# Filler matmuls on the tensor engine while a stage's first units wait for their normalised input

A Trainium2 kernel in raw Bass, reviewed for correctness before it was run.

## The reference

~~~python
import math
import jax
import jax.numpy as jnp
from jax import lax
import numpy as np
import jax, jax.numpy as jnp
D_MODEL = 1024
BATCH = 1
SEQ = 512
DEPTH = 2
N_MIXERS = 2
POOL_WINDOWS = (2, 4, 8, 16)
N_POOL_GROUPS = len(POOL_WINDOWS)
POOL_GROUP_DIM = D_MODEL // N_POOL_GROUPS
HEAD_DIM = 64
N_HEADS = D_MODEL // HEAD_DIM
DIL_CONFIGS = ((128, 1), (512, 4), (2048, 16))
N_DIL_GROUPS = len(DIL_CONFIGS)
ATTN_WIDTH = N_HEADS * HEAD_DIM
QKV_WIDTH = N_DIL_GROUPS * 3 * ATTN_WIDTH
D_FF = 2816
MACARON_WEIGHT = 0.5
ALPHA = (2.0 * DEPTH) ** 0.25
BETA = (8.0 * DEPTH) ** -0.25
LN_EPS = 1e-5
MASK_VALUE = -1e30
def _alibi_slopes():
    n = N_DIL_GROUPS * N_HEADS
    s = 2.0 ** (-8.0 * np.arange(1, n + 1) / n)
    return s.reshape(N_DIL_GROUPS, N_HEADS).astype(np.float32)
def _layer_norm(x, g, b):
    x32 = x.astype(jnp.float32)
    mu = jnp.mean(x32, axis=-1, keepdims=True)
    var = jnp.mean(jnp.square(x32 - mu), axis=-1, keepdims=True)
    y = (x32 - mu) * lax.rsqrt(var + LN_EPS)
    return (y * g.astype(jnp.float32) + b.astype(jnp.float32)).astype(x.dtype)
def _swiglu(x, w_gate, w_up, w_down):
    return (jax.nn.silu(x @ w_gate) * (x @ w_up)) @ w_down
def _pool_mixer(x, w_in, w_group, scale, w_out):
    B, S, _ = x.shape
    u = (x @ w_in).reshape(B, S, N_POOL_GROUPS, POOL_GROUP_DIM).astype(jnp.float32)
    csum = jnp.concatenate([jnp.zeros_like(u[:, :1]), jnp.cumsum(u, axis=1)], axis=1)
    half = jnp.asarray([w // 2 for w in POOL_WINDOWS], dtype=jnp.int32)
    t = jnp.arange(S, dtype=jnp.int32)[:, None]
    lo = jnp.clip(t - half[None, :], 0, S)
    hi = jnp.clip(t + half[None, :], 0, S)
    gidx = jnp.arange(N_POOL_GROUPS)[None, :]
    win_sum = csum[:, hi, gidx] - csum[:, lo, gidx]
    mean = win_sum / (hi - lo).astype(jnp.float32)[None, :, :, None]
    mixed = (mean - u).astype(x.dtype)
    y = jnp.einsum('bsgc,gce->bsge', mixed, w_group).reshape(B, S, D_MODEL) * scale
    return y @ w_out
def _dilated_group(q, k, v, window, dilation, slopes):
    B, S, H, E = q.shape
    d = dilation
    L = S // d
    R = window // (2 * d)
    W = R
    nb = -(-L // W)
    Lp = nb * W
    def to_sub(a):
        return a.reshape(B, L, d, H, E).transpose(0, 2, 3, 1, 4)
    qs = jnp.pad(to_sub(q), ((0, 0),) * 3 + ((0, Lp - L), (0, 0))).reshape(B, d, H, nb, W, E)
    def windows(a):
        ap = jnp.pad(to_sub(a), ((0, 0),) * 3 + ((W, W + Lp - L), (0, 0)))
        ap = ap.reshape(B, d, H, nb + 2, W, E)
        return jnp.concatenate([ap[:, :, :, :-2], ap[:, :, :, 1:-1], ap[:, :, :, 2:]], axis=4)
    kw = windows(k)
    vw = windows(v)
    a_idx = jnp.arange(W)
    c_idx = jnp.arange(3 * W)
    n_idx = jnp.arange(nb)
    rel = c_idx[None, :] - W - a_idx[:, None]
    j = (n_idx[:, None, None] - 1) * W + c_idx[None, None, :]
    valid = (jnp.abs(rel)[None] <= R) & (j >= 0) & (j < L)
    dist = (d * jnp.abs(rel)).astype(jnp.float32)
    bias = -slopes[:, None, None] * dist[None]
    scores = jnp.einsum('bdhnqe,bdhnke->bdhnqk', qs.astype(jnp.float32),
                        kw.astype(jnp.float32)) * (E ** -0.5) + bias[:, None]
    scores = jnp.where(valid, scores, MASK_VALUE)
    lse = jax.nn.logsumexp(scores, axis=-1)
    p = jnp.exp(scores - lse[..., None])
    o = jnp.einsum('bdhnqk,bdhnke->bdhnqe', p, vw.astype(jnp.float32))
    o = o.reshape(B, d, H, Lp, E)[:, :, :, :L].transpose(0, 3, 1, 2, 4).reshape(B, S, H, E)
    lse = lse.reshape(B, d, H, Lp)[..., :L].transpose(0, 3, 1, 2).reshape(B, S, H)
    return o, lse
def _dilated_attention_mixer(x, w_qkv, w_out):
    B, S, _ = x.shape
    qkv = (x @ w_qkv).reshape(B, S, N_DIL_GROUPS, 3, N_HEADS, HEAD_DIM)
    slopes = jnp.asarray(_alibi_slopes())
    outs, lses = [], []
    for g, (window, dil) in enumerate(DIL_CONFIGS):
        o, l = _dilated_group(qkv[:, :, g, 0], qkv[:, :, g, 1], qkv[:, :, g, 2],
                              window, dil, slopes[g])
        outs.append(o)
        lses.append(l)
    wts = jax.nn.softmax(jnp.stack(lses), axis=0)
    o = jnp.sum(wts[..., None] * jnp.stack(outs), axis=0)
    return o.reshape(B, S, ATTN_WIDTH).astype(x.dtype) @ w_out
def first_inputs(seed: int = 0) -> dict:
    key = jax.random.key(seed)
    ks = jax.random.split(key, 16)
    n_pool = (DEPTH + 1) // 2
    n_attn = DEPTH // 2
    f32 = jnp.float32
    def nrm(k, shape, scale):
        return jax.random.normal(k, shape, f32) * scale
    return {
        "x": jax.random.normal(ks[0], (BATCH, SEQ, D_MODEL), f32),
        "ffn1_w_gate": nrm(ks[1], (DEPTH, D_MODEL, D_FF), D_MODEL ** -0.5),
        "ffn1_w_up": nrm(ks[2], (DEPTH, D_MODEL, D_FF), D_MODEL ** -0.5),
        "ffn1_w_down": nrm(ks[3], (DEPTH, D_FF, D_MODEL), BETA * D_FF ** -0.5),
        "ffn2_w_gate": nrm(ks[4], (DEPTH, D_MODEL, D_FF), D_MODEL ** -0.5),
        "ffn2_w_up": nrm(ks[5], (DEPTH, D_MODEL, D_FF), D_MODEL ** -0.5),
        "ffn2_w_down": nrm(ks[6], (DEPTH, D_FF, D_MODEL), BETA * D_FF ** -0.5),
        "ln_gain": 1.0 + nrm(ks[7], (DEPTH, 3, D_MODEL), 0.02),
        "ln_bias": nrm(ks[8], (DEPTH, 3, D_MODEL), 0.02),
        "pool_w_in": nrm(ks[9], (n_pool, D_MODEL, D_MODEL), D_MODEL ** -0.5),
        "pool_w_group": nrm(ks[10], (n_pool, N_POOL_GROUPS, POOL_GROUP_DIM, POOL_GROUP_DIM),
                            POOL_GROUP_DIM ** -0.5),
        "pool_scale": 1.0 + nrm(ks[11], (n_pool, D_MODEL), 0.1),
        "pool_w_out": nrm(ks[12], (n_pool, D_MODEL, D_MODEL), BETA * D_MODEL ** -0.5),
        "attn_w_qkv": nrm(ks[13], (n_attn, D_MODEL, QKV_WIDTH), D_MODEL ** -0.5),
        "attn_w_out": nrm(ks[14], (n_attn, ATTN_WIDTH, D_MODEL), BETA * ATTN_WIDTH ** -0.5),
    }
def first_block(x, ffn1_w_gate, ffn1_w_up, ffn1_w_down, ffn2_w_gate, ffn2_w_up, ffn2_w_down,
              ln_gain, ln_bias, pool_w_in, pool_w_group, pool_scale, pool_w_out,
              attn_w_qkv, attn_w_out):
    for i in range(DEPTH):
        h = _swiglu(x, ffn1_w_gate[i], ffn1_w_up[i], ffn1_w_down[i])
        x = _layer_norm(ALPHA * x + MACARON_WEIGHT * h, ln_gain[i, 0], ln_bias[i, 0])
        if i % N_MIXERS == 0:
            p = i // N_MIXERS
            m = _pool_mixer(x, pool_w_in[p], pool_w_group[p], pool_scale[p], pool_w_out[p])
        else:
            a = i // N_MIXERS
            m = _dilated_attention_mixer(x, attn_w_qkv[a], attn_w_out[a])
        x = _layer_norm(ALPHA * x + m, ln_gain[i, 1], ln_bias[i, 1])
        h = _swiglu(x, ffn2_w_gate[i], ffn2_w_up[i], ffn2_w_down[i])
        x = _layer_norm(ALPHA * x + MACARON_WEIGHT * h, ln_gain[i, 2], ln_bias[i, 2])
    return x
N_A = DEPTH // 2
N_B = DEPTH - N_A
N_META = 16
A_EXPAND = 128
A_HEADS = D_MODEL // A_EXPAND
A_DV = D_MODEL // A_HEADS
A_CHUNK = 64
B_HEADS = 16
B_HDIM = D_MODEL // B_HEADS
Q_BLOCK = 128
FG_BIAS_INIT = 2.0
D_FF_2 = ((8 * D_MODEL // 3 + 63) // 64) * 64
CONV_W = 3
EPS = 1e-6
def rmsnorm(x, g):
    xf = x.astype(jnp.float32)
    y = xf * lax.rsqrt(jnp.mean(xf * xf, axis=-1, keepdims=True) + EPS)
    return (y * g.astype(jnp.float32)).astype(x.dtype)
def causal_dwconv(u, w):
    C = u.shape[-1]
    return lax.conv_general_dilated(
        u, w[:, None, :].astype(u.dtype), window_strides=(1,),
        padding=[(CONV_W - 1, 0)], dimension_numbers=("NWC", "WIO", "NWC"),
        feature_group_count=C)
def conv_ffn(x, w_up, conv_w, w_down):
    u = causal_dwconv(x @ w_up, conv_w)
    gate, val = jnp.split(u, 2, axis=-1)
    return (jax.nn.silu(gate) * val) @ w_down
def gla_chunks(q, k, v, logf, s0):
    b = jnp.cumsum(logf, axis=3)
    b_last = b[..., -1:, :]
    q_in = q * jnp.exp(b)
    k_in = k * jnp.exp(-b)
    k_out = k * jnp.exp(b_last - b)
    C = q.shape[3]
    causal = jnp.tril(jnp.ones((C, C), dtype=bool))
    attn = jnp.where(causal, jnp.einsum("bhnck,bhnsk->bhncs", q_in, k_in), 0.0)
    o_intra = jnp.einsum("bhncs,bhnsv->bhncv", attn, v)
    dS = jnp.einsum("bhnck,bhncv->bhnkv", k_out, v)
    decay = jnp.exp(b_last[..., 0, :])
    def step(S, inp):
        d, ds = inp
        return d[..., :, None] * S + ds, S
    S_fin, S_in = lax.scan(step, s0, (jnp.moveaxis(decay, 2, 0), jnp.moveaxis(dS, 2, 0)))
    S_in = jnp.moveaxis(S_in, 0, 2)
    o_inter = jnp.einsum("bhnck,bhnkv->bhncv", q_in, S_in)
    return o_intra + o_inter, S_fin
def hgrn2_mixer(x, w_in, lb, head_gain, w_out):
    Bsz, T, _ = x.shape
    q, f_pre, i, g = jnp.split(x @ w_in, 4, axis=-1)
    f = lb + (1.0 - lb) * jax.nn.sigmoid(f_pre.astype(jnp.float32))
    logf = jnp.log(f)
    k = 1.0 - f
    def heads(t):
        return t.astype(jnp.float32).reshape(Bsz, T, A_HEADS, -1).transpose(0, 2, 1, 3)
    qh, kh, vh, lh = heads(q), heads(k), heads(i), heads(logf)
    def meta_part(t):
        return t[:, :, :N_META][:, :, None]
    def real_part(t):
        return t[:, :, N_META:].reshape(Bsz, A_HEADS, -1, A_CHUNK, t.shape[-1])
    s0 = jnp.zeros((Bsz, A_HEADS, A_EXPAND, A_DV), jnp.float32)
    o_meta, s_meta = gla_chunks(meta_part(qh), meta_part(kh), meta_part(vh), meta_part(lh), s0)
    o_real, _ = gla_chunks(real_part(qh), real_part(kh), real_part(vh), real_part(lh), s_meta)
    o = jnp.concatenate([o_meta.reshape(Bsz, A_HEADS, N_META, A_DV),
                         o_real.reshape(Bsz, A_HEADS, T - N_META, A_DV)], axis=2)
    o = o.transpose(0, 2, 1, 3)
    o = o * lax.rsqrt(jnp.mean(o * o, axis=-1, keepdims=True) + EPS)
    o = o * head_gain.astype(jnp.float32).reshape(A_HEADS, A_DV)
    o = o.reshape(Bsz, T, D_MODEL).astype(x.dtype) * jax.nn.silu(g)
    return o @ w_out
def shared_kv(h, kv_norm, kv_w, fg_b):
    Bsz, T, _ = h.shape
    proj = rmsnorm(h, kv_norm) @ kv_w
    k = proj[..., :D_MODEL].reshape(Bsz, T, B_HEADS, B_HDIM).transpose(0, 2, 1, 3)
    v = proj[..., D_MODEL:2 * D_MODEL].reshape(Bsz, T, B_HEADS, B_HDIM).transpose(0, 2, 1, 3)
    zf = proj[..., 2 * D_MODEL:].astype(jnp.float32) + fg_b.astype(jnp.float32)
    c = jnp.cumsum(jax.nn.log_sigmoid(zf), axis=1).transpose(0, 2, 1)
    return k, v, c
def fox_mixer(x, w_q, w_out, k, v, c):
    Bsz, T, _ = x.shape
    q = (x @ w_q).reshape(Bsz, T, B_HEADS, B_HDIM).transpose(0, 2, 1, 3)
    scale = 1.0 / np.sqrt(B_HDIM).astype(np.float32)
    bounds = [(0, N_META)] + [(N_META + n * Q_BLOCK, N_META + (n + 1) * Q_BLOCK)
                              for n in range((T - N_META) // Q_BLOCK)]
    outs = []
    for s, e in bounds:
        logits = jnp.einsum("bhqd,bhkd->bhqk", q[:, :, s:e], k[:, :, :e]).astype(jnp.float32) * scale
        logits = logits + (c[:, :, s:e, None] - c[:, :, None, :e])
        mask = jnp.arange(s, e)[:, None] >= jnp.arange(e)[None, :]
        p = jax.nn.softmax(jnp.where(mask, logits, -1e30), axis=-1)
        outs.append(jnp.einsum("bhqk,bhkd->bhqd", p.astype(v.dtype), v[:, :, :e]))
    o = jnp.concatenate(outs, axis=2).transpose(0, 2, 1, 3).reshape(Bsz, T, D_MODEL)
    return o @ w_out
def second_inputs(seed: int = 0) -> dict:
    key = jax.random.key(seed)
    ks = jax.random.split(key, 16)
    D = D_MODEL
    def nrm(k, shape, scale):
        return jax.random.normal(k, shape, jnp.float32) * scale
    return {
        "x": nrm(ks[0], (BATCH, SEQ, D), 1.0),
        "meta_tokens": nrm(ks[1], (N_META, D), 1.0),
        "norm_gains": 1.0 + nrm(ks[2], (DEPTH, 4, D), 0.05),
        "a_w_in": nrm(ks[3], (N_A, D, 4 * D), D ** -0.5),
        "a_lb_logits": nrm(ks[4], (N_A + 1, D), 0.1),
        "a_head_norm": 1.0 + nrm(ks[5], (N_A, D), 0.05),
        "a_w_out": nrm(ks[6], (N_A, D, D), D ** -0.5),
        "kv_norm": 1.0 + nrm(ks[7], (D,), 0.05),
        "kv_w": nrm(ks[8], (D, 2 * D + B_HEADS), D ** -0.5),
        "fg_b": FG_BIAS_INIT + nrm(ks[9], (B_HEADS,), 0.1),
        "b_w_q": nrm(ks[10], (N_B, D, D), D ** -0.5),
        "b_w_out": nrm(ks[11], (N_B, D, D), D ** -0.5),
        "ffn_w_up": nrm(ks[12], (DEPTH, D, 2 * D_FF_2), D ** -0.5),
        "ffn_conv": nrm(ks[13], (DEPTH, CONV_W, 2 * D_FF_2), CONV_W ** -0.5),
        "ffn_w_down": nrm(ks[14], (DEPTH, D_FF_2, D), D_FF_2 ** -0.5),
    }
def second_block(x, meta_tokens, norm_gains, a_w_in, a_lb_logits, a_head_norm, a_w_out,
              kv_norm, kv_w, fg_b, b_w_q, b_w_out, ffn_w_up, ffn_conv, ffn_w_down):
    Bsz = x.shape[0]
    meta = jnp.broadcast_to(meta_tokens[None].astype(x.dtype), (Bsz, N_META, D_MODEL))
    h = jnp.concatenate([meta, x], axis=1)
    lb_all = jnp.cumsum(jax.nn.softmax(a_lb_logits.astype(jnp.float32), axis=0), axis=0)
    k_sh = v_sh = c_sh = None
    for l in range(DEPTH):
        g = norm_gains[l]
        hn = rmsnorm(h, g[0])
        if l < N_A:
            mix = hgrn2_mixer(hn, a_w_in[l], lb_all[l], a_head_norm[l], a_w_out[l])
        else:
            if l == N_A:
                k_sh, v_sh, c_sh = shared_kv(h, kv_norm, kv_w, fg_b)
            j = l - N_A
            mix = fox_mixer(hn, b_w_q[j], b_w_out[j], k_sh, v_sh, c_sh)
        h = h + rmsnorm(mix, g[1])
        ff = conv_ffn(rmsnorm(h, g[2]), ffn_w_up[l], ffn_conv[l], ffn_w_down[l])
        h = h + rmsnorm(ff, g[3])
    return h[:, N_META:]
def setup_inputs(seed=0):
    out = dict(first_inputs(seed))
    for name, value in second_inputs(seed + 1).items():
        if name != "x":
            out[name + "_2"] = value
    return out
def reference(
    x, ffn1_w_gate, ffn1_w_up, ffn1_w_down, ffn2_w_gate, ffn2_w_up, ffn2_w_down, ln_gain,
    ln_bias, pool_w_in, pool_w_group, pool_scale, pool_w_out, attn_w_qkv, attn_w_out,
    meta_tokens_2, norm_gains_2, a_w_in_2, a_lb_logits_2, a_head_norm_2, a_w_out_2, kv_norm_2,
    kv_w_2, fg_b_2, b_w_q_2, b_w_out_2, ffn_w_up_2, ffn_conv_2, ffn_w_down_2,
):
    x = first_block(
        x, ffn1_w_gate, ffn1_w_up, ffn1_w_down, ffn2_w_gate, ffn2_w_up, ffn2_w_down, ln_gain,
        ln_bias, pool_w_in, pool_w_group, pool_scale, pool_w_out, attn_w_qkv, attn_w_out,
    )
    return second_block(
        x, meta_tokens_2, norm_gains_2, a_w_in_2, a_lb_logits_2, a_head_norm_2, a_w_out_2,
        kv_norm_2, kv_w_2, fg_b_2, b_w_q_2, b_w_out_2, ffn_w_up_2, ffn_conv_2, ffn_w_down_2,
    )
_drawn_inputs = setup_inputs
def setup_inputs(seed=0):
    import zlib
    import numpy as np
    out = dict(_drawn_inputs(seed))
    spreads = {}
    factors = {}
    for name, (base, spread) in spreads.items():
        noise = np.random.default_rng([zlib.crc32(name.encode()), seed]).standard_normal(out[name].shape)
        drawn = base * np.exp(spread * noise) if base else spread * noise
        out[name] = jnp.asarray(drawn.astype(out[name].dtype))
    for name, factor in factors.items():
        out[name] = (out[name] * factor).astype(out[name].dtype)
    return out
~~~

## The kernel before

This version passed the check below.

Parts that the change does not touch are left out, as marked.

~~~python
from contextlib import ExitStack
import numpy as np
import concourse.bass as bass
from concourse import mybir
F32 = mybir.dt.float32
F32R = mybir.dt.float32r
ACT = mybir.ActivationFunctionType
ALU = mybir.AluOpType
AX_X = mybir.AxisListType.X
P = 128
D = 1024
KD = D // P
S = 512
META = 16
T = S + META
FF = 2816
KF = FF // P
FF2 = 2752
RING = 4
AHEAD = 2
ALPHA = 4.0 ** 0.25
LN_EPS = 1e-5
EPS = 1e-6
POOL_WINDOWS = (2, 4, 8, 16)
PAD = 8
ON_SCALAR = (3, 7)
LATE = {1: 4, 3: 1}
K_CHUNKS = (8, 8, 6)
HEADS = 16
HD = 64
DIL = ((64, 1), (64, 4), (64, 16))
R4 = 4
NI = S // R4
MASKED = -1e30
CH = 64
FG = 32
FOX_JOBS = tuple((0, b) for b in range(5)) + tuple((1, b) for b in (0, 1, 2, 4, 3))
FOX_AT = {-(-16 * (m + 1) // len(FOX_JOBS)): m for m in range(len(FOX_JOBS))}
NCH = S // CH
# ... lines 40 to 51 left out
PARAM, N_PARAM = param_columns()
C_ID = 0
C_MEAN = C_ID + P
C_POOL = C_MEAN + P
C_BIAS = C_POOL + 4 * S
WIN = 2 * P
N_BIAS = 4 * WIN
C_SLOPE = C_BIAS + N_BIAS
C_CHUNK = C_SLOPE + HEADS
C_KEEP = C_CHUNK + T
C_CAUSAL = C_KEEP + S
N_CONST = C_CAUSAL + P
def constants():
# ... lines 65 to 73 left out
    c[:, C_BIAS:C_BIAS + 2 * WIN] = np.tile(np.where(dist <= DIL[0][0], -dist, MASKED), (1, 2))
# ... lines 75 to 80 left out
    c[:, C_BIAS + 2 * WIN:C_BIAS + 4 * WIN] = np.tile(far, (1, 2))
# ... lines 82 to 86 left out
    c[:, C_KEEP:C_KEEP + S] = np.tile(np.where(keep, np.finfo(np.float32).max, 0.0), (1, S // P))
# ... lines 88 to 158 left out
STAGES, UNITS = plan()
# ... lines 160 to 226 left out
def build(nc, wstream, xT, metaT, params, consts, out):
    with ExitStack() as ctx:
# ... lines 229 to 236 left out
        def sem(name):
            return ctx.enter_context(nc.semaphore(name))
# ... lines 239 to 246 left out
        par = at("par", [P, N_PARAM])
        ident = at("ident", [P, P])
        mean_w = at("mean_w", [P, P])
        slopes = at("slopes", [P, HEADS])
        stat = at("stat", [P, 8])
# ... lines 252 to 316 left out
        f_otok = at("f_otok", [P, 5, P])
        f_probT = at("f_probT", [P, 2, 5, P], offset=mixer0)
        f_prob = pair
        ps = ctx.enter_context(nc.psum_tensor("ps", [P, 8, 512], F32))
        s_load = [sem(f"s_load{i}") for i in range(RING)]
        s_init = sem("s_init")
        s_x = [[sem(f"s_x{h}{k}") for k in range(KD // 2)] for h in range(2)]
        s_tab = sem("s_tab")
        s_hi = sem("s_hi")
        s_lo = sem("s_lo")
        s_unit = sem("s_unit")
        s_evac = sem("s_evac")
        s_silu = sem("s_silu")
        s_hhi = sem("s_hhi")
        s_hlo = sem("s_hlo")
        s_sq = sem("s_sq")
        s_sum = sem("s_sum")
        s_za = sem("s_za")
        s_ua = sem("s_ua")
        s_stat = sem("s_stat")
        s_var = sem("s_var")
        s_cen = sem("s_cen")
        s_nrm = sem("s_nrm")
        s_aff = sem("s_aff")
        s_affs = sem("s_affs")
        s_affv = sem("s_affv")
        s_xhi = sem("s_xhi")
        s_xlo = sem("s_xlo")
        s_res = sem("s_res")
        s_eps = sem("s_eps")
        s_pad = sem("s_pad")
        s_win = sem("s_win")
        A = {name: sem("s_a_" + name) for name in (
            "vtr", "val", "score", "add", "top", "wide", "far", "top_all", "scoreT", "addT", "x",
            "exp", "pv", "rec", "att")}
        s_mixed = sem("s_mixed")
        s_sum2 = sem("s_sum2")
        s_rst = sem("s_rst")
        s_root1 = sem("s_root1")
        s_root2 = sem("s_root2")
        s_mx = sem("s_mx")
        s_add = sem("s_add")
        s_sqr = sem("s_sqr")
        s_sqp = sem("s_sqp")
        s_y = sem("s_y")
        s_zero = sem("s_zero")
        s_cv = sem("s_cv")
        s_gate = sem("s_gate")
        s_h = sem("s_h")
        G = {name: sem("s_g_" + name) for name in (
            "tab", "neg", "lb", "f", "k", "ln", "c", "eb", "enb", "d", "ed", "qin", "kin", "kout", "turn", "kt",
            "vt", "mt", "score", "clip", "at", "ds", "state", "o", "oe", "sq", "ms", "eps", "lnr", "rs", "og")}
        FX = {name: sem("s_f_" + name) for name in (
            "tab", "one", "c", "vtr", "val", "b", "score", "max", "exp", "pT", "pTe", "rec", "pv", "on", "oT", "oe")}
        s_out = sem("s_out")
        def two_banks(tok):
            return tok == T
        def psv(slot, tok=S):
            if two_banks(tok):
                return ps[:, 2 * slot:2 * slot + 2, 0:T // 2]
            return ps[:, 2 * slot, 0:S]
        def sbv(ap, tok=S):
            if two_banks(tok):
                return ap.rearrange("p (a b) -> p a b", a=2)
            return ap[:, META:T]
        def halves(tok):
            return [(0, 0, T // 2), (1, T // 2, T // 2)] if two_banks(tok) else [(0, META, S)]
        def half_of(tok, h):
            return (h * (T // 2), T // 2) if two_banks(tok) else (META + h * (S // 2), S // 2)
        def half_cols(tok, h):
            c0, n = half_of(tok, h)
            return slice(c0, c0 + n)
        def half_bank(slot, tok, h):
            return ps[:, 2 * slot + h, 0:half_of(tok, h)[1]]
        def beside(st, k, tile=None, split=None):
            two = (3, 6) if st["kind"] == "project2" else (2, 5)
            tiles, units = ({-1: (0, 1), two[0]: (2,), two[1]: (3,)},) * 2 \
                if len(st["chunks"]) == 1 else ({4: (0,)}, {0: (1,), 3: (2,), 5: (3,)})
            for q in tiles.get(k, ()) if tile else ():
                tile(q)
            for j in units.get(k, ()) if split else ():
                if j < st["lead"]:
                    u = st["u0"] + len(st["chunks"]) * KD + j
                    split(u, u % RING)
        def own_units(st):
            n = len(st["chunks"])
            return range(st["u0"] + n * (KD - st["halved"]) + AHEAD,
                         st["u0"] + n * KD + (st["lead"] > 0 and n * st["halved"] < RING))
        def par_of(name, k):
            return par[:, PARAM[name] + k:PARAM[name] + k + 1]
        def scaled_of(name, k):
            return scaled[:, PARAM[name] + k:PARAM[name] + k + 1]
        def by_residue(ap):
            return ap.rearrange("p (r i) -> p i r", r=R4)
        def in_order(ap):
            return ap.rearrange("p (i r) -> p i r", r=R4)
        def past(eng, s, n):
            if not (isinstance(n, int) and n < 1):
                eng.wait_ge(s, n)
        def window(b):
            return max(P * b - HD, 0), min(P * b + P + HD, S)
        def chunk_parts(c):
            if c < 2:
                return [(WIN * (r - 2 * c) + P * (g - 1), P, (r, g)) for r in (2 * c, 2 * c + 1) for g in (1, 2)]
            out, at_ = [], 0
            for b in (2 * c - 4, 2 * c - 3):
                lo, hi = window(b)
                out.append((at_, hi - lo, b))
                at_ += hi - lo
            return out
        def chunk_width(c):
            return sum(n for _, n, _ in chunk_parts(c))
        def chunk_bias(c):
            at_ = (2 * WIN, 2 * WIN, HD, 0)[c]
            return bias[:, at_:at_ + chunk_width(c)]
        def score_bank(c, half):
            return 2 + 2 * (c % 2) + half
        def attend_bank(w):
            return 2 * w if w < 4 else w % 2
        NJ = len(FOX_JOBS)
        def back(p, m, lag):
            if isinstance(p, int) and NJ * p + m < lag:
                return None
            return (p, m - lag) if m >= lag else (p - 1, m - lag + NJ)
        def fox_block(b):
            return (META + P * (b - 1), META + P * b) if b else (0, META)
        def out_count(p, m):
            return p * 5 + max(m - 4, 0)
        def by_bank(lo, hi):
            return [(c, min(hi, e) - c, b) for b, c, e in ((0, lo, 512), (1, max(lo, 512), hi)) if c < min(hi, e)]
        block = ctx.enter_context(nc.Block())
        @block.sync
        def _(sp):
            x_in = xT.rearrange("(k p) t -> p k t", p=P)
            sp.dma_start(raw[:, 0], wstream[0]).then_inc(s_load[0], 16)
            for h in range(2):
                for k in range(0, KD, 2):
                    sp.dma_start(res[:, k:k + 2, half_cols(S, h)], x_in[:, k:k + 2, h * (S // 2):(h + 1) * (S // 2)])\
                        .then_inc(s_x[h][k // 2], 16)
                    if h == 0 and k == 0:
                        sp.dma_start(raw[:, 1], wstream[1]).then_inc(s_load[1], 16)
                for u in (2, 3) if h == 0 else ():
                    sp.dma_start(raw[:, u], wstream[u]).then_inc(s_load[u], 16)
            for dst, src in ((par[:, :], params), (ident[:, :], consts[:, C_ID:C_ID + P]),
                             (mean_w[:, :], consts[:, C_MEAN:C_MEAN + P]),
                             (slopes[:, :], consts[:, C_SLOPE:C_SLOPE + HEADS]),
                             (res[:, :, 0:META], metaT.rearrange("(k p) t -> p k t", p=P))):
                sp.dma_start(dst, src).then_inc(s_init, 16)
            whole = UNITS // RING
            with sp.Fori(1, whole) as i:
                for j in range(RING):
                    sp.wait_ge(s_lo, i * RING + (j - RING + 1))
                    sp.dma_start(raw[:, j], wstream[bass.ds(i * RING + j, 1)].rearrange("a p k n -> (a p) k n"))\
                        .then_inc(s_load[j], 16)
            for u in range(whole * RING, UNITS):
                sp.wait_ge(s_lo, u - RING + 1)
                sp.dma_start(raw[:, u % RING], wstream[u]).then_inc(s_load[u % RING], 16)
            for h in range(2):
                c0, n = half_of(T, h)
                skip = META if h == 0 else 0
                for k in range(0, KD, 2):
                    sp.wait_ge(s_add, STAGES[-1]["a0"] - 2 * KD + KD * h + k + 2)
                    sp.dma_start(out.rearrange("(k p) t -> p k t", p=P)[:, k:k + 2, c0 + skip - META:c0 + n - META],
                                 res[:, k:k + 2, c0 + skip:c0 + n]).then_inc(s_out, 16)
            sp.wait_ge(s_out, KD * 16)
        @block.tensor
        def _(pe):
            x_src = (x_hi, x_lo)
            h_src = (h_hi, h_lo)
            def products(bank, slot, wt, src, k, c0, n, first, last):
                hi, lo = src
                for q, (w, x) in enumerate(((w_hi, hi), (w_lo, hi), (w_hi, lo))):
                    m = pe.matmul(ps[:, bank, 0:n], w[:, slot, wt, :], x[:, k, c0:c0 + n],
                                  start=first and q == 0, stop=last and q == 2)
                return m
            def unit(u, slot, tile_slot, tok, src, k0, kn, first=True, last=True, ready=None, between=None):
                pe.wait_ge(s_lo, u + 1)
                for k in range(kn):
                    if ready is not None:
                        pe.wait_ge(ready[0], ready[1] + k)
                    for a, c0, n in halves(tok):
                        m = products(2 * tile_slot + a, slot, k, src, k0 + k, c0, n,
                                     first and k == 0, last and k == kn - 1)
                    if k == kn - 1:
                        m.then_inc(s_unit, 1)
                    if between is not None:
                        between(k)
            late = []
            def first_units(st, count, tok):
                if st["t0"]:
                    pe.wait_ge(s_evac, st["t0"] - st["held"])
                    pe.wait_ge(s_za, st["z0"])
                groups = ((0, 1), (2, 3)) if count == 4 else ((0,), (1,))
                hi, lo = x_src
                x0 = st["x0"] - 2 * KD
                def product(h, j, k, w, x, start, stop):
                    c0, n = half_of(tok, h)
                    bank, at0 = (2 * j + h, 0) if two_banks(tok) else (2 * j, h * n)
                    return pe.matmul(ps[:, bank, at0:at0 + n], w[:, (st["u0"] + j) % RING, k, :],
                                     x[:, k, c0:c0 + n], start=start, stop=stop)
                for group, k, j in ((g, k, j) for g in groups for k in range(KD) for j in g):
                    if k == 0:
                        pe.wait_ge(s_lo, st["u0"] + j + 1)
                    if j == 0:
                        pe.wait_ge(s_xhi, x0 + k + 1)
                    product(0, j, k, w_hi, hi, k == 0, False)
                    product(0, j, k, w_lo, hi, False, False)
                    for f in late:
                        f(j, k)
                for k in range(KD):
                    pe.wait_ge(s_xlo, x0 + k + 1)
                    for j in range(count):
                        product(0, j, k, w_hi, lo, False, k == KD - 1)
                if st["t0"]:
                    pe.wait_ge(s_evac, st["t0"])
                for group, k, j in ((g, k, j) for g in groups for k in range(KD) for j in g):
                    if j == 0:
                        pe.wait_ge(s_xlo, x0 + KD + k + 1)
                    product(1, j, k, w_hi, hi, k == 0, False)
                    product(1, j, k, w_lo, hi, False, False)
                    m = product(1, j, k, w_hi, lo, False, k == KD - 1)
                    if k == KD - 1:
                        m.then_inc(s_unit, 1)
                late.clear()
            def glu(st):
                tok = T if st["kind"] == "glu2" else S
                first_units(st, RING, tok)
                with pe.Fori(1, 2 * KF // 4) as i:
                    for j in range(4):
                        u, t = st["u0"] + 4 * i + j, st["t0"] + 4 * i + j
                        pe.wait_ge(s_evac, t - RING + 1)
                        unit(u, (st["u0"] + j) % RING, j, tok, x_src, 0, KD)
            def project(st):
                chunks, tok, halved = st["chunks"], T if st["kind"] == "project2" else S, st["halved"]
                src = x_src if st.get("source") == "x" else h_src
                s_in, in0 = (s_xlo, st["x0"]) if src is x_src else (s_hlo, st["h0"])
                in0 -= sum(chunks)
                full = KD - halved
                steps = squared = 0
                for n in range(full):
                    pe.wait_ge(s_evac, st["t0"] + n - RING + 1)
                    k0 = 0
                    for c, kn in enumerate(chunks):
                        u = st["u0"] + len(chunks) * n + c
                        unit(u, u % RING, n % RING, tok, src, k0 + st.get("src0", 0), kn, c == 0, c == len(chunks) - 1,
                             ready=(s_in, in0 + k0 + 1) if n == 0 else None)
                        k0 += kn
                for h in range(2):
                    c0, width = half_of(tok, h)
                    for n in range(full, KD):
                        if h == 0:
                            pe.wait_ge(s_evac, st["t0"] + n - RING + 1)
                        k0 = 0
                        for c, kn in enumerate(chunks):
                            u = st["u0"] + len(chunks) * n + c
                            if h == 0:
                                pe.wait_ge(s_lo, u + 1)
                            for k in range(kn):
                                m = products(2 * (n % RING) + h, u % RING, k, src, st.get("src0", 0) + k0 + k,
                                             c0, width, k0 + k == 0, k0 + k == sum(chunks) - 1)
                                if k == kn - 1:
                                    m.then_inc(s_unit if h else s_ua, 1)
                                steps += h
                                if h and steps == 5:
                                    sums_of(st, 0)
                                if h and st.get("outs") and steps >= 20 and steps % 2 == 0 and squared < KD:
                                    squares_of(st, 0, [squared])
                                    squared += 1
                            k0 += kn
                if st.get("outs"):
                    squares_of(st, 0, range(squared, KD))
                if tok == S and st["scaled"]:
                    at1 = (0, 5) if halved == 1 else (0, 7)
                    late.append(lambda j, k: sums_of(st, 1) if (j, k) == at1 else None)
                else:
                    sums_of(st, 1)
                if st.get("outs"):
                    late.append(lambda j, k: squares_of(st, 1, [k]) if j == st["lead"] // 2 else None)
            def sums_of(st, h):
                full = KD - st["halved"]
                if st["kind"] == "project":
                    if not st["n0"]:
                        pe.wait_ge(s_init, 5 * 16)
                    for q in range(2):
                        pe.wait_ge(s_sum, st["q0"] + 2 * full + 2 * st["halved"] * (h + 1) + q)
                        pe.matmul(ps[:, h + 2 * q, 0:S // 2], mean_w[:, :], sums[:, q, half_cols(S, h)],
                                  start=True, stop=True).then_inc(s_stat, 1)
                else:
                    if st["halved"] == 1:
                        pe.wait_ge(s_evac, st["t0"] + 6)
                    elif h == 0:
                        pe.wait_ge(s_za, st["z0"] + 2)
                    else:
                        pe.wait_ge(s_evac, st["t0"] + 6)
                    pe.wait_ge(s_sum2, st["j0"] + 1 + full + st["halved"] * (h + 1))
                    pe.matmul(ps[:, h, 0:T // 2], mean_w[:, :], sums[:, 1, half_cols(T, h)], start=True, stop=True)\
                        .then_inc(s_rst, 1)
            def squares_of(st, h, tiles):
                for k in tiles:
                    pe.wait_ge(s_sqr, st["s0"] + KD * h + k + 1)
                    pe.matmul(ps[:, 2 + h, 0:T // 2], mean_w[:, :], pair[:, k % 2, half_cols(T, h)],
                              start=k == 0, stop=k == KD - 1).then_inc(s_sqp, 1)
            def renorm(st):
                squares_of(st, 0, range(KD))
                late.append(lambda j, k: squares_of(st, 1, [k]) if j == 1 else None)
            def pool_in(st):
                first_units(st, RING, S)
                for n in range(RING, KD):
                    u, t = st["u0"] + n, st["t0"] + n
                    pe.wait_ge(s_evac, t - RING + 1)
                    unit(u, u % RING, n % RING, S, x_src, 0, KD)
            def pool_group(st):
                for v in range(2):
                    u = st["u0"] + v
                    pe.wait_ge(s_lo, u + 1)
                    for w in range(KD):
                        n, k = 4 * v + w // 2, 4 * v + 2 * (w // 4) + w % 2
                        t = st["t0"] + n
                        if k % 2 == 0:
                            pe.wait_ge(s_evac, t - RING + 1)
                        pe.wait_ge(s_hlo, st["h0"] - KD + k + 1)
                        m = products(2 * (n % RING), u % RING, w, h_src, k, META, S, k % 2 == 0, k % 2 == 1)
                    m.then_inc(s_unit, 1)
            def attend1(st):
                def head(half):
                    return slice(HD * half, HD * half + HD)
                def turn_values(p, g):
                    v = 3 * p + g
                    pe.wait_ge(s_evac, st["t0"] + 9 * p + 7 + g)
                    if v >= 1:
                        pe.wait_ge(A["val"], v)
                    if p >= 1:
                        pe.wait_ge(A["att"], 2 * p)
                    for i in range(R4):
                        m = pe.transpose(ps[:, 6 + g % 2, i * P:(i + 1) * P], vT[:, v % 2, i * P:(i + 1) * P],
                                         ident[:, :])
                    m.then_inc(A["vtr"], 1)
                def chunk(p, c, swap, done):
                    buf = p % 2
                    for at_, n, what in chunk_parts(c):
                        for half in range(2):
                            hs = head(half)
                            if c < 2:
                                r, g = what
                                q, k = (qk[hs, buf, 2 * g + x, r * P:(r + 1) * P] for x in (0, 1))
                                own, other = (k, q) if swap else (q, k)
                            else:
                                lo, hi = window(what)
                                own = qk[hs, buf, swap, P * what:P * what + P]
                                other = qk[hs, buf, 1 - swap, lo:hi]
                            m = pe.matmul(ps[:, score_bank(c, half), at_:at_ + n], own, other, start=True, stop=True)
                    m.then_inc(done, 1)
                def scores(p, c):
                    if c == 0:
                        pe.wait_ge(s_evac, st["t0"] + 9 * p + 6)
                    if c < 2 and p >= 1:
                        pe.wait_ge(A["addT"], 8 * p)
                    if c >= 2:
                        pe.wait_ge(A["add"], 8 * p + 2 * c - 2)
                    chunk(p, c, 0, A["score"])
                def widen(p):
                    for kind in range(2):
                        for half in range(2):
                            if kind == 0:
                                pe.wait_ge(A["top"], 8 * p + 7 + half)
                            for b in range(R4):
                                n = (1 - kind) * R4 + b
                                m = pe.transpose(ps[:, 2 + 2 * kind + half, b * P:(b + 1) * P],
                                                 top_q[:, half, n:n + 1].to_broadcast([P, P]), ident[:, :])
                            m.then_inc(A["wide"], 1)
                def scores_turned(p, c):
                    if c < 2:
                        pe.wait_ge(A["top_all"], 2 * p + 2)
                    else:
                        pe.wait_ge(A["addT"], 8 * p + 2 * c - 2)
                    chunk(p, c, 1, A["scoreT"])
                def weigh(p, half, near):
                    out = ps[:, 6 + half, :]
                    if not near:
                        pe.wait_ge(A["val"], 3 * p + 3)
                        for r in range(R4):
                            if r % 2 == 0:
                                pe.wait_ge(A["exp"], 8 * p + r + half + 1)
                        for g in (1, 2):
                            for r in range(R4):
                                pe.matmul(out[:, r * P:(r + 1) * P], val[:, r, g, HD * half:HD * half + P],
                                          probT[:, half, r // 2, WIN * (r % 2) + P * (g - 1):WIN * (r % 2) + P * g],
                                          start=(g, r) == (1, 0), stop=False, skip_group_check=True)
                        return
                    by_r = out.rearrange("p (r i) -> p r i", r=R4)
                    for c in (2, 3):
                        pe.wait_ge(A["exp"], 8 * p + 2 * c + half + 1)
                        for at_, n, b in chunk_parts(c):
                            lo, hi = window(b)
                            m = pe.matmul(by_r[:, :, lo // R4:hi // R4], val[:, b, 0, HD * half:HD * half + P],
                                          probT[:, half, c, at_:at_ + n].rearrange("p (r i) -> p r i", r=R4),
                                          start=False, stop=(c, b) == (3, 3), skip_group_check=True)
                    m.then_inc(A["pv"], 1)
                def second_part(p, t):
                    if t in (4, 8, 13, 18):
                        scores_turned(p, (4, 8, 13, 18).index(t))
                    if t == 24:
                        weigh(p, 0, False)
                    if t == 30:
                        weigh(p, 0, True)
                    if t == 33:
                        weigh(p, 1, False)
                    if t == 36:
                        weigh(p, 1, True)
# ... lines 726 to 754 left out
            def hgrn(st):
# ... lines 756 to 758 left out
                def turn_and_score(n):
# ... lines 760 to 767 left out
                    for b in range(4):
                        pe.transpose(ps[:, 4, P * b:P * b + P], g_kout[:, cols(b)], ident[:, :])
                    for b in range(4):
                        pe.transpose(ps[:, 5, P * b:P * b + P], g_v[:, cols(b)], ident[:, :])
                    pe.transpose(ps[0:META, 6, 0:P], g_kout[:, 0:META], ident[:, :])
                    pe.transpose(ps[0:META, 6, P:2 * P], g_v[:, 0:META], ident[:, :]).then_inc(G["turn"], 1)
                    for b in range(4):
                        pe.matmul(ps[:, 7, P * b:P * b + P], g_kin[:, cols(b)], g_qin[:, cols(b)],
# ... lines 776 to 789 left out
                def outputs(n):
                    pe.wait_ge(G["state"], NCH * (n + 1))
                    pe.matmul(ps[:, 6, 0:META], g_mt[:, 1, :], g_atm[:, :], start=True, stop=True)
                    for b in range(4):
                        pe.matmul(ps[:, 7, P * b:P * b + P], g_vt[:, b, :], g_at[:, b, :], start=True, stop=False)
                        for j in (2 * b, 2 * b + 1):
                            m = pe.matmul(ps[:, 7, CH * j:CH * j + CH], g_state[:, j, :],
                                          g_qin[:, META + CH * j:META + CH * j + CH], start=False, stop=j == 2 * b + 1)
                    m.then_inc(G["o"], 1)
                def mean_square(n):
                    pe.wait_ge(G["sq"], n + 1)
                    for a, c0, w in halves(T):
                        m = pe.matmul(ps[:, 4 + a, 0:w], mean_w[:, :], pair[:, 0, c0:c0 + w], start=True, stop=True)
                    m.then_inc(G["ms"], 1)
                def step(n, odd, before, before2):
# ... lines 805 to 807 left out
                    for j in range(2 if start else 0, 4):
# ... lines 809 to 813 left out
                        if j >= 1 and before:
                            (turn_and_score, state_steps, outputs)[j - 1](n - 1)
                step(0, 0, False, False)
                step(1, 1, True, False)
                step(2, 0, True, True)
                step(3, 1, True, True)
# ... lines 820 to 827 left out
            def fox_values(st):
                def turn(v):
# ... lines 830 to 832 left out
                    for b in range(4):
                        pe.transpose(ps[:, 4 + v % 2, P * b:P * b + P],
                                     pair[:, v % 2, META + P * b:META + P * b + P], ident[:, :])
                    pe.transpose(ps[0:META, 6 + v % 2, 0:P], pair[:, v % 2, 0:META], ident[:, :])\
                        .then_inc(FX["vtr"], 1)
                first_units(st, 2, T)
# ... lines 839 to 844 left out
            def fox(st):
                def head(half):
                    return slice(HD * half, HD * half + HD)
                def scores(p, m, buf):
# ... lines 849 to 860 left out
                    for c, n, k in by_bank(0, nk):
                        pe.matmul(at_bank(P, c, n, k), f_a[:, q0:q0 + P], f_b[:, half, c:c + n],
                                  start=True, stop=False)
                    for c, n, k in by_bank(nk - own, nk):
                        pe.matmul(at_bank(own, c, n, k), ident[0:own, 0:own],
                                  f_mask[0:own, c - nk + own:c - nk + own + n], start=False, stop=False)
                    for c, n, k in by_bank(0, nk):
                        mm = pe.matmul(at_bank(P, c, n, k), f_qk[hs, buf, 1, q0:q0 + P], f_qk[hs, buf, 0, c:c + n],
                                       start=False, stop=True)
                    mm.then_inc(FX["score"], 1)
                def turn(p, m):
                    pe.wait_ge(FX["exp"], NJ * p + m + 1)
                    past(pe, FX["pTe"], NJ * p + m)
                    mm = pe.transpose(ps[0:META, 5, 0:P], f_prob[:, m % 2, 0:META], ident[:, :])
                    for j in range(FOX_JOBS[m][1]):
                        mm = pe.transpose(ps[:, 4, P * j:P * j + P],
                                          f_prob[:, m % 2, META + P * j:META + P * j + P], ident[:, :])
                    mm.then_inc(FX["pT"], 1)
                def turn_out(p, m):
                    pe.transpose(ps[:, 7, P:2 * P], f_otok[:, FOX_JOBS[m][1], :], ident[:, :]).then_inc(FX["oT"], 1)
                def weigh(p, m):
                    half, b = FOX_JOBS[m]
# ... lines 883 to 885 left out
                    for j in range(b):
                        mm = pe.matmul(ps[:, 7, 0:HD], f_probT[:, m % 2, 1 + j, :], f_val[:, j, cols],
                                       start=False, stop=j == b - 1)
                    mm.then_inc(FX["pv"], 1)
                def job(p, m, buf, only_from=0):
# ... lines 891 to 915 left out
                pe.wait_ge(s_hlo, st["h0"])
                pair_step(0, 0, 0, False)
                pair_step(1, 1, 1, True)
                pair_step(2, 2, 0, True)
# ... lines 920 to 934 left out
        def _(act):
# ... lines 936 to 1222 left out
            def hgrn(st):
# ... lines 1224 to 1283 left out
                act.activation(g_lb[:, 0:2, :], g_lb[:, 0:2, :], ACT.Exp).then_inc(G["lb"], 1)
                step(0, 0, False, False)
                step(1, 1, True, False)
                step(2, 0, True, True)
                step(3, 1, True, True)
# ... lines 1289 to 1321 left out
            def fox(st):
# ... lines 1323 to 1345 left out
                def pair_step(p, q, buf, jobs):
                    for c in range(1, 2 * KD + 1):
# ... lines 1348 to 1356 left out
                        if jobs and c in FOX_AT:
                            job(p - 1, FOX_AT[c])
                pair_step(0, 0, 0, False)
                pair_step(1, 1, 1, True)
                pair_step(2, 2, 0, True)
# ... lines 1362 to 1379 left out
        def _(dve):
# ... lines 1381 to 1757 left out
            def hgrn(st):
# ... lines 1759 to 1867 left out
                dve.wait_ge(G["neg"], 1)
                step(0, 0, False, False)
                step(1, 1, True, False)
                step(2, 0, True, True)
                step(3, 1, True, True)
# ... lines 1873 to 1928 left out
            def fox(st):
                def key_side(p, half):
                    dve.tensor_scalar(f_b[:, half, :], f_c[:, :],
                                      ident[:, bass.ds(2 * p + (FG + half), 1)],
                                      ident[:, bass.ds(2 * p + half, 1)], ALU.mult, ALU.add)\
                        .then_inc(FX["b"], 1)
                def job(p, m, only_from=0):
# ... lines 1936 to 1981 left out
                key_side(0, 0)
                pair_step(0, 0, False)
                pair_step(1, 1, True)
                pair_step(2, 2, True)
# ... lines 1986 to 2079 left out
def kernel(**inputs):
    import concourse.bacc as bacc
    from concourse.bass_utils import run_bass_kernel_spmd
    arrays = host_arrays({k: np.asarray(v) for k, v in inputs.items()})
    nc = bacc.Bacc("TRN2", target_bir_lowering=False, num_devices=1)
    args = [nc.dram_tensor(k, a.shape, F32, kind="ExternalInput").ap() for k, a in arrays.items()]
    out = nc.dram_tensor("out", (D, S), F32, kind="ExternalOutput").ap()
# ... lines 2087 to 2090 left out
~~~

## The change

At a stage boundary the tensor engine idles while the normalised activations of the first half arrive tile by tile, so its clock gate may throttle. `first_units` now issues short fp32 matmuls of `ident` and `mean_w` during those waits: three on entry, and two before each later `s_xhi` wait. They write 128 columns of PSUM bank 0 from `T // 2` on, columns that no first-half product uses. `start=False` keeps them from clearing the accumulation in the same bank, and the very first stage skips them because its constants are not loaded yet.

~~~diff
--- before.py
+++ after.py
@@ -513,12 +513,19 @@
                     c0, n = half_of(tok, h)
                     bank, at0 = (2 * j + h, 0) if two_banks(tok) else (2 * j, h * n)
                     return pe.matmul(ps[:, bank, at0:at0 + n], w[:, (st["u0"] + j) % RING, k, :],
                                      x[:, k, c0:c0 + n], start=start, stop=stop)
+                def keep_busy(times):
+                    for _ in range(times if st["t0"] else 0):
+                        pe.matmul(ps[:, 0, T // 2:T // 2 + P], ident[:, :], mean_w[:, :], start=False, stop=False,
+                                  skip_group_check=True)
+                keep_busy(3)
                 for group, k, j in ((g, k, j) for g in groups for k in range(KD) for j in g):
                     if k == 0:
                         pe.wait_ge(s_lo, st["u0"] + j + 1)
                     if j == 0:
+                        if k:
+                            keep_busy(2)
                         pe.wait_ge(s_xhi, x0 + k + 1)
                     product(0, j, k, w_hi, hi, k == 0, False)
                     product(0, j, k, w_lo, hi, False, False)
                     for f in late:
~~~

## The check

The check is the build for the chip, then a run in the instruction-level simulator with its race detector on. The run must end, and the outputs must be finite and agree with the reference within bounds. The ways it can end:

A. it passes
B. a data race: two accesses to the same memory (SBUF, PSUM or DRAM) that nothing orders, a PSUM bank conflict among them
C. a semaphore race: a wait that different increments can meet, or an increment or clear that is not ordered with a wait and can change what the wait sees
D. deadlock or hang: instructions wait on each other for ever, whether the build finds the cycle, the simulator stops, or the run times out
E. NaN or inf turns up in an output or on the way
F. wrong values: finite, but they differ from the reference by more than the check allows
G. a read of memory that was never written or still holds another tile's data, or an access out of bounds
H. the build refuses the kernel: no space, an operand or instruction that the hardware rules do not allow, or a check of the builder such as low-precision accumulation
I. the chip stops the program with an error

## The review, before the run

**Operands.** `ident` and `mean_w` are fp32 SBUF constants of [128, 128], already used as matmul operands. The `if st["t0"]` guard skips stage 0. The first project stage runs `pe.wait_ge(s_init, 5 * 16)` in `sums_of` before any later `first_units`, so both are loaded. Safe.

**Columns.** The filler covers bank 0, columns 264 to 391.
- For `tok == T`, the half-0 product of j = 0 uses columns 0 to 263, and `psv` evacuates only `0:T // 2`. There is no overlap.
- For `tok == S`, half 0 uses columns 0 to 255. Half 1 uses 256 to 511 and does overlap, but it comes later in PE order and its first product has `start=True`, so the residue is overwritten.

**Accumulation bits.** The filler has `start=False`, so it clears no bits and the half-0 partial sum survives. After a LayerNorm project, the statistics matmul in bank 0 had `start=True`. The first filler there meets clear bits in its columns and overwrites; later ones add small finite values, or overwrite again once the first product's `start=True` has cleared the bits. No NaN and no wrong sum. `skip_group_check=True` is already used in `weigh`.

**Semaphores.** The filler increments nothing and adds no wait, so counts are unchanged and no cycle appears.

**Fillers at k >= 1.** They follow `pe.wait_ge(s_xhi, x0 + k)` from the previous trip and a product that already wrote bank 0. They need no more ordering than the old code had.

**`keep_busy(3)` on entry (least trusted).** It runs after only these two waits:
- `pe.wait_ge(s_evac, st["t0"] - st["held"])`
- `pe.wait_ge(s_za, st["z0"])`

It runs before the first `s_xhi` wait. The question is who may still read bank 0.

In a `project` stage, `sums_of(st, 0)` is issued at `steps == 5` of the half-1 pass. It writes the half-0 mean to `ps[:, 0, 0:S // 2]` and its companion to bank 2, then raises `s_stat`. Another engine reads bank 0 for the LayerNorm.

After that the PE does the remaining half-1 products: 17 of 22 k-steps with `halved == 1`, or 27 of 32 with `halved == 4`. That loop has no wait, because every wait in it is under `h == 0`.

The two entry waits cover evacuations that precede the statistics. `s_za` counts half-0 evacuations, which `s_sum` already required. `s_evac` excludes the held tiles. Neither says that the mean has been read.

In the old code the first write to bank 0 came after `s_xhi >= x0 + 1`. That value cannot arrive before the mean is used, so the wait protected the bank. The three new matmuls jump ahead of it.

The bytes are disjoint, 0 to 255 against 264 to 391, but the bank and all four quadrants are shared. The Trainium skill's PSUM page says a PE write and a VectorE or ScalarE access collide per bank and quadrant, even at disjoint columns.

The surrounding code keeps to whole banks: late half-1 statistics go to banks 1 and 3 while products use the even banks, and held tiles sit in odd banks.

This arises at the LayerNorm-to-next-stage boundaries, first at `pool_in`. After a `project2` with `outs`, `squares_of(st, 0, ...)` waits on `s_sqr`, which should follow the bank-0 read. `renorm` waits likewise, so those boundaries look ordered.

**Remaining doubt.** The reader's code is not shown. A detector that compares only bytes, or only accesses that coincide in time, could let this through.

Chances: A 31, B 60, C 1, D 1, E 1, F 2, G 1, H 2, I 1.

Forecast: B.

## The result

The version failed with a data race.

~~~text
PsumBankConflict: PSUM bank conflict (core 0): PE WRITE(ps) and the earlier Activation READ(ps) both use PSUM bank 0, partitions 0-31, and nothing orders them: the earlier instruction is Activation instruction #139 and engine PE is only synchronized with Activation instructions through #137. Two engines may not access one 2048-byte PSUM bank within the same 32-partition quadrant at the same time, reads included and whether or not their bytes overlap (here partitions 0-127 on Activation and 0-127 on PE): the bank is one single-ported RAM per partition and the hardware does not arbitrate. On trn2 the NEFF runs to completion and NRT reports TRAINIUM_NC_ERROR_TYPE_PSUM_COLLISION (NRT_EXEC_COMPLETED_WITH_ERR, code 1004), a colliding read can return corrupted data and a colliding Activation or DVE write is mostly dropped; measured for every pairing of a PE write, an Activation read or write and a DVE read or write in one block, clean across quadrants and across banks. Order the two with a semaphore wait, or put them on different banks. (neuron-cc's scheduler fences such pairs, in a pass concourse does not run; Tile serializes the accesses to each PSUM bank.)
Prior Instruction I-16696 : ACT Activation out=[dt.float32@pair_64_set+544:[[1056, 128], [1, 256]]] in=[dt.float32@ps_set:[[4096, 128], [1, 256]], 0, 1, 0] func=ActivationFunctionType.Square  update:S[s_var]++1
Current Instruction I-1207 :  PE Matmult wait:S[s_za]>=1 out=[dt.float32@ps_set+264:[[4096, 128], [1, 128]]] in=[dt.float32@mean_w_57_set:[[128, 128], [1, 128]], dt.float32@ident_56_set:[[128, 128], [1, 128]]] start_tensor_calc=False stop_tensor_calc=False tile_size=(128, 128) tile_position=(0, 0) 
~~~

## The repair

A later version passed the same check. Against the failing version:

~~~diff
--- before.py
+++ after.py
@@ -510,19 +510,19 @@
                 hi, lo = x_src
                 x0 = st["x0"] - 2 * KD
                 def product(h, j, k, w, x, start, stop):
                     c0, n = half_of(tok, h)
                     bank, at0 = (2 * j + h, 0) if two_banks(tok) else (2 * j, h * n)
                     return pe.matmul(ps[:, bank, at0:at0 + n], w[:, (st["u0"] + j) % RING, k, :],
                                      x[:, k, c0:c0 + n], start=start, stop=stop)
                 def keep_busy(times):
                     for _ in range(times if st["t0"] else 0):
-                        pe.matmul(ps[:, 0, T // 2:T // 2 + P], ident[:, :], mean_w[:, :], start=False, stop=False,
+                        pe.matmul(ps[:, 4, T // 2:T // 2 + P], ident[:, :], mean_w[:, :], start=False, stop=False,
                                   skip_group_check=True)
                 keep_busy(3)
                 for group, k, j in ((g, k, j) for g in groups for k in range(KD) for j in g):
                     if k == 0:
                         pe.wait_ge(s_lo, st["u0"] + j + 1)
                     if j == 0:
                         if k:
                             keep_busy(2)
                         pe.wait_ge(s_xhi, x0 + k + 1)
~~~

## Why

**The fault.** The change puts `keep_busy(3)` on entry to `first_units`, before the first `pe.wait_ge(s_xhi, x0 + k + 1)`. Its matmuls write `ps[:, 0, T // 2:T // 2 + P]`. With T = 528 that is bank 0, columns 264 to 391, on all partitions. The message shows this output as `ps_set+264` with 128 columns.

**The other access.** It comes from the preceding project stage. In its half-1 pass, `if h and steps == 5: sums_of(st, 0)` makes the PE write the first-half mean to `ps[:, h + 2 * q, 0:S // 2]` with h = 0 and q = 0. That is bank 0, columns 0 to 255. An Activation Square then reads those 256 columns into `pair` and raises `s_var`. That is the prior instruction of the message.

**What lies between on the PE.**
- After raising `s_stat`, the PE runs the rest of the half-1 products. Their waits stand under `if h == 0`, so nothing there waits for a reader of the mean.
- It then enters `first_units`, which waits on `pe.wait_ge(s_evac, st["t0"] - st["held"])` and `pe.wait_ge(s_za, st["z0"])`.
- The flagged matmul carries `wait:S[s_za]>=1`. It is therefore a filler issued directly after these waits, not one behind an `s_xhi` wait.
- The waits concern tile evacuations, and neither is raised by the Square. By the message the PE is at that point synchronized with Activation instructions only through #137, while the Square is #139.

**Why the old code was safe.** Its first write to bank 0 in `first_units` stood behind `s_xhi`. The normalised tile that raises it depends on the variance, and so on this Square. One wait thus served as data dependency and as bank guard. The entry fillers jump ahead of it. The fillers of `keep_busy(2)` follow the `s_xhi` wait of the previous k and do not have this gap.

Columns 264 to 391 and 0 to 255 share no byte. The rule goes by bank and 32-partition quadrant, so they conflict all the same.

**The repair.** One token changes: bank 0 becomes bank 4. No wait is added.
- The statistics matmuls of the project stages and of `renorm` write banks 0 to 3: `h + 2 * q` and `h` in `sums_of`, `2 + h` in `squares_of`. Their results are therefore not read from bank 4. `mean_square` does write banks 4 and 5, but inside the `hgrn` stage.
- In a project stage, bank 4 holds tiles with n % RING == 2, so tile 6 last. If tile 6 is halved, bank 4 holds its first half. Its reader is an evacuation, the kind of event the two entry waits cover.
- With `halved` 1 or 4, the second halves lie in odd banks.
- All fillers run on entry, before the loop, or at `j == 0`, in the first group. With `count == 4` they precede the first j = 2 product, whose `start=True` clears bank 4's bits. For `tok == S`, the half-1 product overwrites the filler columns. For `tok == T`, `psv` does not evacuate columns from 264 on, and in `hgrn` and `fox_values` the transposes overwrite bank 4 before it is read in full.

The repair removes the shared bank and does not merely hide the pair from the check. Its later version passed. The two `keep_busy` calls, the operands and the `st["t0"]` guard are unchanged.

**Not settled.** The values of `held` and `z0`, and the evacuation code, are left out, so the cover for bank 4 rests partly on the passing run. A wait value of 1 fits an early boundary but does not prove which one. The message reports one conflict, so other boundaries or a VectorE reader of bank 0 may also have been exposed. Nothing shown measures whether the fillers save time.

## On a chip

It can do harm on a chip: the Trainium skill's PSUM page says a TensorE write and a ScalarE read in one bank and quadrant at once raise PSUM_COLLISION (status 1004), even at disjoint columns, and that colliding reads mostly get wrong data, here the mean used for the variance. That rests on the skill page and the tool message; whether the two accesses would meet in time at this place is not shown.

## The review in hindsight

The review was right, and it named the very call the tool stopped on: "`keep_busy(3)` on entry (least trusted)."

The deciding step was to ask which reader of bank 0 the two entry waits leave uncovered. It followed `sums_of(st, 0)` to its bank-0 write, found no wait in the rest of the half-1 loop, and noted that the old first write stood behind `s_xhi`. It then applied the rule by bank and quadrant although the bytes are disjoint.

The reader was left as "another engine"; the run shows it is the Activation Square that raises `s_var`. The statement that `s_za` counts evacuations "which `s_sum` already required" rests on lines left out, so it was an inference there; the message shows only that the wait on `s_za` did not cover the Square.

## What to carry to other kernels

When an instruction is moved or added ahead of a wait, list everything that wait protected, not only the data it was named for; a wait for an input may also be the only guard on a PSUM bank. Check PSUM by bank and 32-partition quadrant, because free columns in a bank another engine still reads are not free. For scratch matmul output, check that every earlier access to the bank by another engine, read or write, is covered by a wait that stands before the scratch write, that later accesses are ordered after it, and that no accumulation open in the bank loses its bits.
